# A change to a kernel

A Trainium2 kernel in raw Bass. Each change is traced through the code before it is run; then its result is given, and at the end why.

## The inputs

From the reference program:

~~~python
D_MODEL = 1024
BATCH = 1
SEQ = 256
DEPTH = 2
HEAD_DIM = 64
N_HEAD_SLOTS = D_MODEL // HEAD_DIM
MIX_WIDTH = N_HEAD_SLOTS * HEAD_DIM
HEADS_PER_MIXER = N_HEAD_SLOTS // 2
KV_HEADS = 2
GROUP = HEADS_PER_MIXER // KV_HEADS
HQ = HEADS_PER_MIXER * HEAD_DIM
KVW = KV_HEADS * HEAD_DIM
Q_BLOCK = 128
NSA_CMP_LEN = 32
NSA_CMP_STRIDE = 16
NSA_SEL_LEN = 64
NSA_SEL_TOP = 8
NSA_WINDOW = 512
NSA_FORCE = 1e4
SWA_WINDOW = 128
MOBA_BLOCK = 256
MOBA_TOP = 3
MOBA_Q_CHUNK = 32
REL_BUCKETS = 32
REL_MAX_DIST = 128
D_FF = ((8 * D_MODEL // 3 + 255) // 256) * 256
RMS_EPS = 1e-6
NEG = -1e30
AB_WIDTH = HQ + 6 * KVW + 3 * HEADS_PER_MIXER + HQ + 2 * KVW
CD_WIDTH = HQ + 2 * KVW + 3 * HQ
N_EVEN = (DEPTH + 1) // 2
N_ODD = DEPTH // 2
DEPTH_2 = 1
MIX_WIDTH_2 = D_MODEL
ATTN_WIDTH = MIX_WIDTH_2 // 2
N_Q_HEADS = ATTN_WIDTH // HEAD_DIM
N_KV_HEADS = 2
KV_WIDTH = N_KV_HEADS * HEAD_DIM
TOK_WIDTH = MIX_WIDTH_2 - ATTN_WIDTH
N_TOK_HEADS = TOK_WIDTH // HEAD_DIM
CHUNK = 128
def setup_inputs(seed=0):
    out = dict(first_inputs(seed))
    for name, value in second_inputs(seed + 1).items():
        if name != "x":
            out[name + "_2"] = value
    return out
def setup_inputs(seed=0):
    import zlib
    import numpy as np
    out = dict(_drawn_inputs(seed))
    spreads = {}
    factors = {'swa_sinks': 8.0,
     'b_ada_2': 5.744,
     'g_norm1_2': 5.083,
     'g_q_2': 8.0,
     'g_k_2': 8.0,
     'g_tok_v_2': 8.0,
     'b_s_2': 8.0,
     'g_attn_out_2': 7.397,
     'g_tok_out_2': 7.247,
     'g_norm2_2': 5.274,
     'b_conv_2': 8.0}
    for name, (base, spread) in spreads.items():
        noise = np.random.default_rng([zlib.crc32(name.encode()), seed]).standard_normal(out[name].shape)
        drawn = base * np.exp(spread * noise) if base else spread * noise
        out[name] = __import__('jax').numpy.asarray(drawn.astype(out[name].dtype))
    for name, factor in factors.items():
        out[name] = (out[name] * factor).astype(out[name].dtype)
    return out
~~~

## The kernel

This version passes the check below. Parts that the changes do not touch are left out, as marked.

~~~python
import math
from contextlib import ExitStack
import numpy as np
import concourse.bass as bass
from concourse import mybir
F32 = mybir.dt.float32
F32R = mybir.dt.float32r
ALU = mybir.AluOpType
ACT = mybir.ActivationFunctionType
AX = mybir.AxisListType.X
P = 128
D = 1024
KT = D // P
S = 256
QT = S // P
HD = 64
H = 8
G = 2
FF = 2816
FT = FF // P
REL = 32
NCMP, CLEN, CSTR = 15, 32, 16
EPS = 1e-6
BIG = 1e30
UW = 1024
COPIES = 16
RING = 6
MW = 3 * D
HW = S + 2
# ... lines 30 to 33 left out
for _name, _n in (("ab", AB_UNITS), ("f0", FFN_UNITS), ("cd", CD_UNITS), ("f1", FFN_UNITS),
                  ("sb", SB_UNITS), ("f2", FFN_UNITS)):
# ... lines 36 to 38 left out
CONST = {}
_c = 0
for _name, _n in (("ident", P), ("ones", P), ("cmpmask", QT * 16), ("rowvalid", QT), ("select", P), ("headmask", H),
                  ("blockones", P), ("rot", P), ("tri", P), ("neg1", P), ("cos", S), ("sin", S),
                  ("stickmask", 3 * P)):
# ... lines 44 to 62 stand in the diff
                      ("f0", ((2, SCALE), (2, SHIFT), (1, GATE), (3, SCALE), (3, SHIFT))),
# ... lines 64 to 69 left out
    JOBS_END[_name] = len(JOBS)
# ... lines 71 to 76 left out
def shape_constants():
    c = np.zeros((P, CONST_COLS), np.float32)
    def put(name, a):
        at, n = CONST[name]
# ... lines 81 to 122 left out
    rel = np.zeros((REL + 2, 768), np.float32)
    rel[rel_bucket(far), np.arange(512)] = -1.0
# ... lines 125 to 129 left out
        self.sem, self.n, self.i, self.per = sem, 0, None, 0
# ... lines 131 to 142 left out
def build_program(nc, A):
    with ExitStack() as ctx:
        def sb(name, shape, dt=F32):
            return ctx.enter_context(nc.sbuf_tensor(name, shape, dt))
        def sem(name):
            return ctx.enter_context(nc.semaphore(name))
        x = sb("x", [P, KT, S])
        hH = sb("hH", [P, KT, HW], F32R)
        hL = sb("hL", [P, KT, HW], F32R)
        raw = sb("raw", [P, RING, UW])
        wH = sb("wH", [P, RING, UW], F32R)
        wL = sb("wL", [P, RING, UW], F32R)
        modbuf = sb("modbuf", [P, 4, D])
        crow = sb("crow", [P, 2, D])
# ... lines 157 to 159 left out
        vt = sb("vt", [P, QT, 5, P])
        strips = sb("strips", [P, 8, S, 2])
        wst = strips[:, 0:2, :, :].rearrange("p a s j -> p (a s j)").rearrange("p (h c) -> p h c", h=H)
        bc = sb("bc", [P, QT, 16, H])
        otok = sb("otok", [P, QT, D])
        tt = otok[:, :, :].rearrange("p q (k s) -> p (q k) s", s=S)
        cw = otok[:, :, :].rearrange("p q n -> p (q n)").rearrange("p (l e) -> p l e", e=HD)
        sn = sb("sn", [P, 2, 512])
        pr = sb("pr", [P, 2, 512])
        pt = sb("pt", [P, 2, 512])
        sq = sb("sq", [P, 2, 512])
        lnms = sb("lnms", [P, S])
        rstd = sb("rstd", [P, S])
        aH = sb("aH", [P, 4, S], F32R)
        aL = sb("aL", [P, 4, S], F32R)
        gwH = sb("gwH", [P, KT, 24], F32R)
        gwL = sb("gwL", [P, KT, 24], F32R)
        con = sb("con", [P, CONST_COLS])
        par = sb("par", [P, PARAM_COLS])
        mv = sb("mv", [P, 6, KT])
        sc1 = sb("sc1", [P, 6, KT])
# ... lines 181 to 197 left out
        bank = [ctx.enter_context(nc.psum_tensor(f"bank{i}", [P, 512], F32)) for i in range(8)]
# ... lines 199 to 201 left out
        def param(name, rows=P):
            at, n = PARAM[name]
            return par[0:rows, at:at + n]
        def strip(n, cols=slice(0, S)):
            return strips[:, n // 2, cols, n % 2]
        ident, ones = const("ident"), const("ones")
        normw = param("normw").rearrange("p (n k) -> p n k", k=KT)
        modb = param("modb").rearrange("p (m j) -> p m j", j=24)
# ... lines 210 to 213 left out
        rel = strips[0:REL + 2, 0:2, :, :].rearrange("p a s j -> p (a s j)")[:, 0:768]
        hot_cmp = proj[:, 9:13, :].rearrange("p a s -> p (a s)")
        par_landed = sem("par_landed")
        con_landed = sem("con_landed")
        x_landed = [sem(f"x_landed{i}") for i in range(2)]
        rel_landed = sem("rel_landed")
        hot_landed = sem("hot_landed")
        raw_full = [sem(f"raw_full{i}") for i in range(RING)]
        hi_ready = [sem(f"hi_ready{i}") for i in range(3)]
        lo_ready = [sem(f"lo_ready{i}") for i in range(3)]
        unit_used = [sem(f"unit_used{i}") for i in range(3)]
# ... lines 225 to 227 left out
        mod_used = sem("mod_used")
        c_landed = sem("c_landed")
        shift_psum = sem("shift_psum")
        kc_zero = sem("kc_zero")
        cw_landed = sem("cw_landed")
        table_half = sem("table_half")
# ... lines 234 to 236 left out
        misc_psum = sem("misc_psum")
        misc_taken = sem("misc_taken")
        sq_ready = sem("sq_ready")
        pair_ready = sem("pair_ready")
        sq_used = sem("sq_used")
        rstd_ready = sem("rstd_ready")
# ... lines 243 to 249 stand in the diff
        unit_scaled = sem("unit_scaled")
        proj_done = sem("proj_done")
        v_psum = sem("v_psum")
# ... lines 253 to 266 left out
        gw_ready = sem("gw_ready")
# ... lines 268 to 303 left out
        act_done = sem("act_done")
# ... lines 305 to 322 left out
        mixf_ready = sem("mixf_ready")
# ... lines 324 to 332 stand in the diff
        SCALED0 = {"cd": 0, "sb": 18}
# ... lines 334 to 380 left out
        gates_f = sq[0:24, 1, S:2 * S]
# ... lines 382 to 394 left out
        def proj_bank(phase, e):
            if phase == "ab":
                return bank[3] if e == 2 else bank[4 + AB_NUMBER[e] % 2]
            if e in (2, 3):
                return bank[e - 2]
            last = NPROJ[phase] - e
            return bank[4 + e % 2] if last > 2 or phase == "sb" else bank[4 - last]
# ... lines 402 to 414 left out
        def jobs_of(phase, t):
            if phase == "f2":
                return 0
# ... lines 418 to 428 stand in the diff
                return 16 * ((d - JOBS_END["start"]) // 2 + 1)
            return 16 * ((d - JOBS_END["ab"]) // 4 + 1)
        def job_buffer(d):
# ... lines 432 to 434 left out
            if d < JOBS_END["ab"]:
                n = (d - JOBS_END["start"]) % 2
                return modbuf[:, n, :], mod_full[n], job_value(d)
            n = (d - JOBS_END["ab"]) % 4
# ... lines 439 to 444 stand in the diff
        Y_UNIT = {"cd": BASE["cd"] + 18, "sb": BASE["sb"] + 14}
        FIDX = {"ab": 0, "f0": 1, "f1": 2, "f2": 3}
        def wait_y(eng, phase, b):
# ... lines 448 to 451 left out
            else:
                wait_unit(eng, 23 if phase == "ab" else BASE[phase] + 3 * FT - 1)
# ... lines 454 to 460 stand in the diff
        @block.sync
        def _(sp):
# ... lines 463 to 484 stand in the diff
                while Cursor.job < n:
# ... lines 486 to 522 stand in the diff
            for n in range(2):
                for g in range(G):
                    sp.dma_start(cw_values[n][g * HD:(g + 1) * HD],
                                 A["cmp_w"][1][:, n * CLEN // 2:(n + 1) * CLEN // 2]).then_inc(cw_landed, 16)
# ... lines 527 to 554 left out
            for e in range(2, SB_UNITS):
                load_unit(BASE["sb"] + e + RING)
                jobs_upto(JOBS_END["f1"] + min(KT, 2 * e // 3))
                if e == 2:
                    sp.dma_start(wst, A["w_s"]).then_inc(wst_landed, 16)
            ffn("f2")
            for b in range(4):
                sp.wait_ge(out_ready, b + 1)
                sp.dma_start(A["out"][:, 2 * b:2 * b + 2, :], tt[:, 2 * b:2 * b + 2, :]).then_inc(out_stored, 16)
# ... lines 564 to 573 stand in the diff
                pool.dma_start(strips[a:P:8].rearrange("p a s j -> p a (s j)"), diag).then_inc(strips_landed, 16)
        @block.scalar
        def _(act):
            chain = Count(act_done)
            def link(ins):
# ... lines 579 to 595 stand in the diff
                while hi.at < min(n, N_UNITS):
                    split_high(hi.at)
                    hi.at += 1
            def norm_rstd(n):
                act.wait_ge(sq_used, 4 * n + 4)
                link(nc.scalar.activation(lnms[:, :], bank[6][:, 0:S], ACT.Ln, bias=epst[:, 0:1], scale=1.0 / D))
                nc.scalar.activation(rstd[:, :], lnms[:, :], ACT.Exp, scale=-0.5).then_inc(rstd_ready, 1)
            def squares(n, ready, src):
                if n > 0:
# ... lines 605 to 626 stand in the diff
                                     ACT.Copy).then_inc(sh_ready, 1)
            def raw_high(a, k):
                act.wait_ge(x_ready, KT * (a - 1) + k + 1)
                nc.scalar.activation(hH[:, k, 0:S], x[:, k, :], ACT.Copy, scale=sc1[:, a, k:k + 1]).then_inc(hH_ready, 1)
# ... lines 631 to 650 left out
            def unit_column(phase, e, scale=1.0):
                wait_unit(act, BASE[phase] + e)
                nc.scalar.activation(ucol[:, e % 2:e % 2 + 1], proj_bank(phase, e)[:, S:S + 1], ACT.Copy,
                                     scale=scale).then_inc(ucol_ready, 1)
# ... lines 655 to 675 left out
            def ffn(phase, norm, a):
# ... lines 677 to 732 left out
                if phase == "f0":
                    act.wait_ge(c_landed, 32)
                    nc.scalar.activation(crow[:, 1, :], crow[:, 1, :], ACT.Silu).then_inc(csil_ready, 1)
# ... lines 736 to 738 left out
            nc.scalar.preload_act_table_set("natural_log_exp_and_others")
# ... lines 740 to 761 stand in the diff
                if b >= 4:
                    act.wait_ge(pt_psum, b - 3)
                for q, (lo, up) in enumerate(((0, P), (P, 3 * P))):
                    last = nc.scalar.activation(dst[:, lo:up], src[:, lo:up], ACT.Exp, bias=nm[:, b, q:q + 1],
                                                scale=-1.0, accum_out=sm[:, b, q:q + 1])
                last.then_inc(prob_ready, 1)
                if b >= 16:
                    h = ab_head(b)
                    nc.scalar.activation(sinkx[:, h, :], nm[:, b, :], ACT.Exp,
                                         bias=param("sinks")[:, h:h + 1]).then_inc(sink_exp, 1)
# ... lines 772 to 781 left out
            def ab_features_high(f):
# ... lines 783 to 786 left out
                dst = aH[:, f, :] if f < 4 else hH[:, f - 4, 0:S]
                nc.scalar.activation(dst, ab_o_bank(f)[:, 0:S], ACT.Copy).then_inc(fT_high, 1)
# ... lines 789 to 799 stand in the diff
                else:
# ... lines 801 to 808 stand in the diff
            ab_take(7)
# ... lines 810 to 983 left out
        def _(dve):
            chain = Count(dve_done)
            def link(ins):
# ... lines 987 to 1000 stand in the diff
                while lo.at < min(n, N_UNITS):
                    split_low(lo.at)
                    lo.at += 1
# ... lines 1004 to 1020 left out
            def jobs_upto(n):
                while lo.job < n:
                    do_job(lo.job)
                    lo.job += 1
            def take(name):
                dve.wait_ge(misc_psum, misc[name] + 1)
            def taken(ins):
                ins.then_inc(misc_taken, 1)
# ... lines 1029 to 1036 left out
            def norm_a(a):
# ... lines 1038 to 1040 left out
                for k in range(KT):
                    ins = V.scalar_tensor_tensor(out=tt[:, k, :], in0=x[:, k, :], scalar=scale[:, k:k + 1],
# ... lines 1043 to 1045 left out
            def add_pair(n, b):
                buf = squares_buffer(n, b)
                dve.wait_ge(sq_ready, 4 * n + b + 1)
                V.tensor_tensor(buf[:, 0:S], buf[:, 0:S], buf[:, S:2 * S], ALU.add).then_inc(pair_ready, 1)
# ... lines 1050 to 1137 left out
            def ffn(phase, m):
# ... lines 1139 to 1143 left out
                def step(t):
# ... lines 1145 to 1159 left out
                    else:
# ... lines 1161 to 1173 left out
                        for n in range(2):
                            z = sq[:, t % 2, n * S:(n + 1) * S]
                            dst = pr[:, t % 2, n * S:(n + 1) * S]
                            ins = V.scalar_tensor_tensor(out=dst[:, 0:S - 1], in0=z[:, 1:S],
# ... lines 1178 to 1203 left out
            dve.wait_ge(par_landed, 16)
            link(V.tensor_scalar(nsink[:, :], param("sinks"), -1.0, None, ALU.mult))
# ... lines 1206 to 1208 left out
            V.scalar_tensor_tensor(out=sc1[:, 4:6, :], in0=modb[:, 4:6, KT:2 * KT], scalar=1.0, in1=normw[:, 8:10, :],
                                   op0=ALU.add, op1=ALU.mult)
# ... lines 1211 to 1268 stand in the diff
                win = bass.AP(base_ap.tensor, base_ap.offset, [list(base_ap.ap[0]), [1, CLEN], [CSTR, NCMP]])
                V.tensor_tensor(pt[:, n, :].rearrange("p (l n) -> p l n", n=16)[:, :, 0:NCMP], win,
                                bcast(param("pe").unsqueeze(2), [P, CLEN, NCMP]), ALU.add).then_inc(kpe_ready, 1)
# ... lines 1272 to 1282 left out
            def ab_weigh(s):
                t, sums = ab_heads(s)[0], sm[:, 2 * s:2 * s + 2, :]
                if s < 8:
                    dve.wait_ge(prob_ready, 2 * s + 2)
                    link(V.reciprocal(sums, sums))
                    gates = gt[:, :, :].rearrange("p q (g t j) -> p t j g q", g=G, j=3)[:, t, 1 + s % 2]
                    ins = V.tensor_tensor(sums, sums, gates, ALU.mult)
# ... lines 1290 to 1313 left out
            for s in range(AB_STEPS):
# ... lines 1315 to 1340 left out
                if s == 3:
                    take("cscore")
                    for q in range(QT):
# ... lines 1344 to 1346 left out
                        ins = V.tensor_tensor(dst, src, bias, ALU.add)
# ... lines 1348 to 1383 left out
            for e in range(18):
# ... lines 1385 to 1391 stand in the diff
                take_unit("cd", e, CD_SCALE[e])
# ... lines 1393 to 1493 left out
            link(V.tensor_scalar(qgain[:, 0:1], param("gqk")[:, 0:1], 0.125, None, ALU.mult))
# ... lines 1495 to 1500 left out
                        link(V.tensor_scalar(out, src, param("gqk")[:, 1:2], None, ALU.mult))
# ... lines 1502 to 1548 left out
            for q in range(QT):
                ins = V.tensor_tensor(otok[:, q, 0:512].rearrange("p (h d) -> p h d", d=HD),
# ... lines 1551 to 1582 left out
        @block.tensor
# ... lines 1584 to 1591 stand in the diff
                return mm(out, lhs_l, rhs_h, start=False, stop=stop, skip_group_check=True)
            def misc_free(name):
                if misc[name] > 0:
                    pe.wait_ge(misc_taken, misc[name])
            def sum_square(n, b):
                if b == 0 and n >= 1:
                    pe.wait_ge(rstd_ready, n)
# ... lines 1599 to 1608 left out
            def norm_sums(name):
                for b in range(4):
                    sum_square(NORMS.index(name), b)
            def project(phase, e):
# ... lines 1613 to 1616 left out
                slot = p % RING
# ... lines 1618 to 1710 left out
            def keep_clock(bk, n):
                for _ in range(n):
                    mm(bk[:, 384:512], ident, ones, start=True, stop=True, skip_group_check=True)
            def ffn(phase, a):
# ... lines 1715 to 1732 left out
                def down(t, i=None):
# ... lines 1734 to 1736 left out
                    slot = p % RING
# ... lines 1738 to 1759 left out
            def scores(a, h, qtile, ktile):
                r = slice((h // 4) * HD, (h // 4 + 1) * HD)
                q, k = proj[r, qtile + h % 4, :], proj[r, ktile, :]
                bk = bank[4 + slot_of(a)]
# ... lines 1764 to 1820 stand in the diff
                misc_free(name)
                win = pt[:, n, :].rearrange("p (l n) -> p l n", n=16)
# ... lines 1823 to 1834 left out
            def ab_project(e):
                n = AB_NUMBER[e]
                if n >= 2:
                    pe.wait_ge(proj_done, n - 1)
                unit_ready(e)
                slot = e % RING
# ... lines 1841 to 1870 stand in the diff
                if s == 0:
# ... lines 1872 to 1892 left out
            def ab_pv(s):
                t, _, _, vcol = ab_heads(s)
# ... lines 1895 to 1902 left out
                cols = [slice(i * HD, (i + 1) * HD) for i in range(2)]
# ... lines 1904 to 1915 left out
            def ab_out(e):
# ... lines 1917 to 1923 left out
                slot = e % RING
                for m in range(KT):
                    last = three(bank[2 + m // 2][:, (m % 2) * S:(m % 2 + 1) * S], wH[:, slot, m * P:(m + 1) * P],
                                 wL[:, slot, m * P:(m + 1) * P], high, low, kt == 0 and m % 2 == 0, kt == 7)
# ... lines 1928 to 1953 stand in the diff
                if s == 3:
                    misc_free("cscore")
# ... lines 1956 to 2000 left out
            def stick_z(h):
# ... lines 2002 to 2005 left out
                    pe.wait_ge(zabs_ready, h)
# ... lines 2007 to 2013 stand in the diff
                    pe.wait_ge(proj_done, PROJ0["cd"] + 15)
# ... lines 2015 to 2225 left out
    wga = w[:, cuts["ga"]:cuts["ga"] + 24]
# ... lines 2227 to 2258 left out
        put("modb", tiles(a["mod_b"][m // 2, m % 2]), at=24 * m)
    put("modb", tiles(a["b_ada_2"][0]), at=96)
    put("normw", tiles(a["norm_w"].reshape(-1)))
    put("normw", tiles(a["g_norm1_2"][0]), at=64)
    put("normw", tiles(a["g_norm2_2"][0]), at=72)
    put("normw", tiles(a["g_final_2"]), at=80)
    put("gout", tiles(a["g_attn_out_2"][0]))
    put("gout", tiles(a["g_tok_out_2"][0]), at=4)
    put("gqk", np.tile(a["g_q_2"][0], 2)[:, None])
    put("gqk", np.tile(a["g_k_2"][0], 2)[:, None], at=1)
    put("gtokv", np.tile(a["g_tok_v_2"], (P, 1)))
    put("sinks", np.tile(a["swa_sinks"], (P, 1)))
# ... lines 2271 to 2284 left out
        cols = matrices[m][:, j * P:(j + 1) * P]
        mods[n] = cols.reshape(KT, P, P).transpose(1, 0, 2).reshape(P, D) if n in ON_TENSOR else cols.T
    consts, hot_cmp, rel = shape_constants()
# ... lines 2288 to 2305 left out
    aps["table"] = nc.dram_tensor("bias_table", (P, 1024), F32, kind="Internal").ap()
# ... lines 2307 to 2311 left out
~~~

## The check

Each version is built for the chip and then run in the instruction-level simulator with its race detector on. The run must end, and the outputs must be finite and agree with the reference within bounds. A version can fail by a data race, a semaphore race, a deadlock, NaN or inf, wrong values, a read of memory that it has not written, or a refusal by the build. The simulator fills memory that was never written with NaN and refuses most reads of bytes that still belong to an earlier tile.

## Change 1, to the kernel above

~~~diff
--- before.py
+++ after.py
@@ -44,19 +44,20 @@
     CONST[_name] = (_c, _n)
     _c += _n
 CONST_COLS = _c
+CONST_START = CONST["cmpmask"][0]
 CONST_FIRST = CONST["blockones"][0]
 PARAM = {}
 _c = 0
-for _name, _n in (("c", KT), ("modb", 6 * 24), ("normw", 11 * KT), ("relblock", 32),
-                  ("sinks", H), ("wga", KT * 24), ("pe", CLEN), ("gout", 8), ("gqk", 2),
+for _name, _n in (("c", KT), ("modb", 6 * 24), ("normw", 11 * KT), ("sinks", H),
+                  ("relblock", 32), ("wga", KT * 24), ("pe", CLEN), ("gout", 8), ("gqk", 2),
                   ("gtokv", HD), ("conv", FT * 8), ("bs", 4 * P)):
     PARAM[_name] = (_c, _n)
     _c += _n
 PARAM_COLS = _c
-PARAM_FIRST = PARAM["pe"][0]
+PARAM_FIRST = PARAM["relblock"][0]
 SHIFT, SCALE, GATE = range(3)
 MODS = [(0, part * KT + k) for k in range(KT) for part in (SCALE, SHIFT)]
-ON_TENSOR = [2 * k + 1 for k in (1, 3, 5, 6, 7)]
+ON_TENSOR = [2 * KT - 1]
 JOBS = [job for n, job in enumerate(MODS) if n not in ON_TENSOR]
 JOBS_END = {"start": len(JOBS)}
 for _name, _parts in (("ab", ((1, SCALE), (1, SHIFT), (0, GATE))),
@@ -243,7 +244,10 @@
         x_ready = sem("x_ready")
         y_ready = sem("y_ready")
         sh_ready = sem("sh_ready")
-        hf_ready = sem("hf_ready")
+        warm_ready = sem("warm_ready")
+        unit_full = [sem(f"unit_full{i}") for i in range(6)]
+        xr_ready = sem("xr_ready")
+        row_ready = sem("row_ready")
         hH_ready = sem("hH_ready")
         h_ready = sem("h_ready")
         ucol_ready = sem("ucol_ready")
@@ -324,9 +328,9 @@
         mixH_ready = sem("mixH_ready")
         out_ready = sem("out_ready")
         out_stored = sem("out_stored")
-        PAIRED = [1, 3, 5, 7, 10]
+        PAIRED = [0, 1, 3, 5, 7, 10]
         NORMS = ["A0", "B0", "A1", "B1", "A2", "B2", "A3", "B3", "A4", "A5", "A6"]
-        MISC = ["table", "gates", "bc", "gatesT", "cmpk", "cmpv", "vrep", "cscore"]
+        MISC = ["table", "bc", "gates", "gatesT", "cmpk", "cmpv", "vrep", "cscore"]
         misc = {name: i for i, name in enumerate(MISC)}
         PROJ0 = {"ab": 0, "cd": 13, "sb": 31}
         NPROJ = {"ab": 13, "cd": 18, "sb": 14}
@@ -418,11 +422,16 @@
             return 2 if t < 16 else TAIL_JOBS[t]
         strips_flat = strips[:, :, :, :].rearrange("p a s j -> p (a s j)")
         proj_flat = proj[:, :, :].rearrange("p a b -> p (a b)")
-        start_slots = [raw[:, 4, :], raw[:, 5, :], modbuf[:, 0, :], modbuf[:, 1, :], modbuf[:, 2, :], modbuf[:, 3, :],
-                       vt[:, :, :, :].rearrange("p q a b -> p (q a b)")[:, 0:D], proj_flat[:, 0:D], proj_flat[:, D:2 * D],
-                       strips_flat[:, D:2 * D], strips_flat[:, 2 * D:3 * D], strips_flat[:, 3 * D:4 * D],
-                       sn[:, :, :].rearrange("p a b -> p (a b)"), pr[:, :, :].rearrange("p a b -> p (a b)"),
-                       modbuf[:, 0, :], modbuf[:, 2, :]]
+        start_units = [vt[:, :, :, :].rearrange("p q a b -> p (q a b)")[:, 0:D], sn[:, :, :].rearrange("p a b -> p (a b)"),
+                       pr[:, :, :].rearrange("p a b -> p (a b)")]
+        start_values = modbuf[:, 1:4, :]
+        start_units += [start_values[:, c, :] for c in range(3)]
+        start_slots = [raw[:, q, :] for q in range(RING)]
+        start_slots += [modbuf[:, 0, :], proj_flat[:, 0:D], proj_flat[:, D:2 * D], strips_flat[:, D:2 * D],
+                        strips_flat[:, 2 * D:3 * D], raw[:, 2, :], raw[:, 3, :], raw[:, 4, :], raw[:, 5, :],
+                        strips_flat[:, 3 * D:4 * D]]
+        raw_freed = [1, 2, 12, 13, 14, 15]
+        warm = rstd[:, 0:P]
         ON_VECTOR = [n for n in range(2 * KT) if n not in ON_TENSOR]
         def job_value(d):
             if d < JOBS_END["ab"]:
@@ -439,6 +448,8 @@
             return modbuf[:, n, :], job_full[n], job_value(d)
         def cls(p):
             return p % 3, p // 3 + 1
+        def split_count(p):
+            return p // 3 - 1
         def wait_unit(eng, p):
             c, n = cls(p)
             eng.wait_ge(unit_used[c], n)
@@ -454,7 +465,9 @@
         def bcast(ap, shape):
             return ap.broadcast_to(shape)
         def squares_buffer(n, b):
-            return pr[:, b - 2, :] if n > 0 and b >= 2 else sq[:, b % 2, :]
+            if b >= 2:
+                return pr[:, b - 2, :] if n > 0 else pt[:, b - 2, :]
+            return sq[:, b, :]
         def wait_mods(eng, m, *parts):
             eng.wait_ge(mod_used, max(JOBS_DONE[m, part] for part in parts))
         block = ctx.enter_context(nc.Block())
@@ -463,22 +476,28 @@
             def load_unit(p):
                 if p >= N_UNITS:
                     return
-                c, n = cls(p)
+                c = p % 3
                 slot = p % RING
-                if p >= RING:
-                    sp.wait_ge(lo_ready[c], n - 2)
+                if p >= 2 * RING:
+                    sp.wait_ge(lo_ready[c], split_count(p - RING))
+                else:
+                    sp.wait_ge(mod_used, raw_freed[slot])
                 sp.dma_start(raw[:, slot, :], A["weights"][p]).then_inc(raw_full[slot], 16)
             def load_job(d):
                 if d >= JOBS_END["ab"] + 4:
                     sp.wait_ge(mod_used, d - 3)
                 elif d >= JOBS_END["start"] + 2:
                     sp.wait_ge(mod_used, d - 1)
+                else:
+                    sp.wait_ge(unit_used[d - JOBS_END["start"]], 1)
                 dst, landed, _ = job_buffer(d)
                 sp.dma_start(dst, A["mods"][d + len(ON_TENSOR)]).then_inc(landed, 16)
             def load_start_job(q):
-                if q >= 14:
-                    sp.wait_ge(mod_used, ON_VECTOR.index((2, 4)[q - 14]) + 1)
+                if 11 <= q < 15:
+                    sp.wait_ge(mod_used, q - 8)
                 sp.dma_start(start_slots[q], A["mods"][q]).then_inc(start_full[q], 16)
+            def load_start_unit(e):
+                sp.dma_start(start_units[e], A["weights"][e]).then_inc(unit_full[e], 16)
             class Cursor:
                 job = JOBS_END["start"]
             def jobs_upto(n):
@@ -486,37 +505,36 @@
                     load_job(Cursor.job)
                     Cursor.job += 1
             sp.dma_start(par[:, 0:PARAM_FIRST], A["params"][:, 0:PARAM_FIRST]).then_inc(par_landed, 16)
+            sp.dma_start(con[:, 0:CONST_START], A["consts"][:, 0:CONST_START]).then_inc(con_landed, 16)
+            sp.dma_start(rel, A["rel"]).then_inc(rel_landed, 16)
             for half in range(2):
                 ks = slice(half * KT // 2, (half + 1) * KT // 2)
                 sp.dma_start(x[:, ks, :], A["xT"][:, ks, :]).then_inc(x_landed[half], 16)
-                if half == 0:
-                    sp.dma_start(crow[:, 0, :], bass.AP(A["c"].tensor, 0, [[0, P], [1, D]])).then_inc(c_landed, 16)
+            sp.dma_start(crow[:, 0, :], bass.AP(A["c"].tensor, 0, [[0, P], [1, D]])).then_inc(c_landed, 16)
             load_start_job(0)
-            sp.dma_start(con[:, 0:CONST_FIRST], A["consts"][:, 0:CONST_FIRST]).then_inc(con_landed, 16)
+            load_start_unit(0)
             load_start_job(1)
-            load_unit(0)
+            load_start_unit(1)
+            load_start_job(15)
             load_start_job(2)
+            load_start_unit(2)
             load_start_job(3)
-            load_unit(1)
-            load_start_job(4)
-            load_start_job(5)
-            sp.dma_start(rel, A["rel"]).then_inc(rel_landed, 16)
-            load_start_job(6)
-            load_start_job(7)
-            load_unit(2)
-            for q in (8, 9, 10, 11, 12, 13, 15, 14):
+            for e in range(3, 6):
+                load_start_unit(e)
+            for q in range(4, 15):
                 load_start_job(q)
-            load_unit(3)
+            load_unit(6)
             sp.dma_start(hot_cmp, A["hot_cmp"]).then_inc(hot_landed, 16)
-            for p in range(4, RING):
-                load_unit(p)
             sp.dma_start(par[:, PARAM_FIRST:], A["params"][:, PARAM_FIRST:]).then_inc(par_landed, 16)
-            for p in range(6, 8):
-                load_unit(p)
+            sp.dma_start(con[:, CONST_START:CONST_FIRST], A["consts"][:, CONST_START:CONST_FIRST]).then_inc(con_landed, 16)
+            load_unit(7)
+            load_unit(8)
+            load_unit(9)
+            sp.wait_ge(unit_used[2], 2)
             sp.wait_ge(h_ready, KT)
             for g in range(G):
                 sp.dma_start(cw[g * HD:(g + 1) * HD], A["cmp_w"][0]).then_inc(cw_landed, 16)
-            for p in range(8, 12):
+            for p in range(10, 12):
                 load_unit(p)
             jobs_upto(JOBS_END["start"] + 2)
             sp.wait_ge(misc_psum, misc["bc"] + 1)
@@ -564,10 +582,12 @@
             sp.wait_ge(out_stored, 64)
         @block.gpsimd
         def _(pool):
+            nc.gpsimd.memset(warm, 1.0).then_inc(warm_ready, 1)
             nc.gpsimd.memset(kc[:, :, :], 0.0).then_inc(kc_zero, 1)
             nc.gpsimd.memset(epst[:, :], EPS).then_inc(eps_ready, 1)
             pool.wait_ge(table_out, 16)
-            pool.wait_ge(h_ready, KT)
+            pool.wait_ge(mod_used, JOBS_END["start"])
+            pool.wait_ge(shift_psum, 1)
             for a in (0, 4, 1, 5, 2, 6, 3, 7):
                 diag = bass.AP(A["table"].tensor, 2 * (P - 1 - a),
                                [[8 * 1024 - 2 * 8, COPIES], [1024, 8], [1, 2 * S]])
@@ -579,17 +599,17 @@
                 chain.inc(ins)
                 act.wait_ge(chain.sem, chain.now())
             class Cursor:
-                at = 0
+                at = RING
             hi = Cursor()
             def split_high(p, i=None):
                 c, n = cls(p)
                 slot = p % RING
                 if i is None:
-                    act.wait_ge(raw_full[slot], 16 * (p // RING + 1))
-                    if p >= RING:
+                    act.wait_ge(raw_full[slot], 16 * (p // RING))
+                    if p >= 2 * RING:
                         act.wait_ge(unit_used[c], n - 2)
                 else:
-                    act.wait_ge(raw_full[slot], i * 16 + 16 * (p // RING + 1))
+                    act.wait_ge(raw_full[slot], i * 16 + 16 * (p // RING))
                     act.wait_ge(unit_used[c], i * 2 + (n - 2))
                 nc.scalar.activation(wH[:, slot, :], raw[:, slot, :], ACT.Copy).then_inc(hi_ready[c], 1)
             def split_upto(n):
@@ -605,22 +625,26 @@
                     act.wait_ge(sq_used, 4 * n)
                 for b in range(4):
                     ready(b)
-                    if n == 0 and b >= 2:
-                        act.wait_ge(sq_used, b - 1)
                     nc.scalar.activation(squares_buffer(n, b), src(b), ACT.Square).then_inc(sq_ready, 1)
             def norm_a(a):
                 n = NORMS.index(f"A{a}")
                 squares(n, lambda b: act.wait_ge(x_landed[b // 2], 16) if a == 0 else act.wait_ge(x_ready, KT * (a - 1) + 2 * b + 2),
                         lambda b: xfl[:, b * 512:(b + 1) * 512])
                 norm_rstd(n)
-            def first_high(k):
-                act.wait_ge(hf_ready, k + 1)
+            def first_row(k):
+                act.wait_ge(xr_ready, k // 2 + 1)
+                act.wait_ge(mod_used, ON_VECTOR.index(2 * k) + 1)
                 if 2 * k + 1 in ON_TENSOR:
                     act.wait_ge(shift_psum, ON_TENSOR.index(2 * k + 1) + 1)
-                    link(nc.scalar.activation(mv[:, 0, k:k + 1], bank[7][:, k * HD:k * HD + 1], ACT.Identity,
+                    link(nc.scalar.activation(mv[:, 0, k:k + 1], bank[6][:, S:S + 1], ACT.Identity,
                                               bias=modb[:, 0, k:k + 1]))
-                nc.scalar.activation(hH[:, k, 0:S], tt[:, k, :], ACT.Identity,
-                                     bias=mv[:, 0, k:k + 1]).then_inc(hH_ready, 1)
+                else:
+                    act.wait_ge(mod_used, ON_VECTOR.index(2 * k + 1) + 1)
+                nc.scalar.activation(tt[:, k, :], tt[:, k, :], ACT.Identity, bias=mv[:, 0, k:k + 1],
+                                     scale=sc1[:, 0, k:k + 1]).then_inc(row_ready, 1)
+            def first_high(k):
+                act.wait_ge(row_ready, k + 1)
+                nc.scalar.activation(hH[:, k, 0:S], tt[:, k, :], ACT.Copy).then_inc(hH_ready, 1)
             def shift_high(a):
                 wait_mods(act, a, SHIFT)
                 nc.scalar.activation(hH[:, :, S:HW], bcast(mv[:, a, :].unsqueeze(2), [P, KT, 2]),
@@ -740,22 +764,20 @@
             act.wait_ge(par_landed, 16)
             act.wait_ge(eps_ready, 1)
             norm_a(0)
-            first_high(0)
-            split_upto(2)
-            first_high(1)
-            nc.scalar.activation(gwH[:, :, :].rearrange("p k n -> p (k n)"), param("wga"),
-                                 ACT.Copy).then_inc(gw_ready, 1)
-            first_high(2)
-            split_upto(3)
-            first_high(3)
+            first_row(0)
             act.wait_ge(misc_psum, misc["table"] + 1)
             for n in range(2):
-                nc.scalar.activation(pt[:, n, :], bank[n][:, :], ACT.Copy).then_inc(misc_taken if n else table_half, 1)
+                nc.scalar.activation(pt[:, n, :], bank[(2, 7)[n]][:, :],
+                                     ACT.Copy).then_inc(misc_taken if n else table_half, 1)
+            first_high(0)
+            for k in range(1, 7):
+                first_row(k)
+                first_high(k)
             act.wait_ge(table_half, 1)
             act.wait_ge(misc_taken, misc["table"] + 1)
             act.dma_start(A["table"], pt[:, :, :].rearrange("p a b -> p (a b)")).then_inc(table_out, 16)
-            for k in range(4, KT):
-                first_high(k)
+            first_row(7)
+            first_high(7)
             def ab_exp(b):
                 src, dst = ab_neg_tile(b), ab_prob_tile(b)
                 act.wait_ge(neg_ready, b + 1)
@@ -789,11 +811,13 @@
             def ab_take(e):
                 n = AB_NUMBER[e]
                 take_proj("ab", e, proj[:, AB_TILE[n], :], -0.125 if AB_TILE[n] >= 5 else 1.0)
-            split_upto(4)
-            for e in range(3):
+            split_upto(7)
+            for e in range(2):
                 ab_take(e)
-                split_upto(5 + e)
-            split_upto(9)
+            act.wait_ge(par_landed, 32)
+            nc.scalar.activation(gwH[:, :, :].rearrange("p k n -> p (k n)"), param("wga"),
+                                 ACT.Copy).then_inc(gw_ready, 1)
+            ab_take(2)
             for q in range(QT):
                 if q == 0:
                     act.wait_ge(v_psum, 1)
@@ -801,8 +825,9 @@
                     wait_unit(act, 5)
                 nc.scalar.activation(vt[:, q, 0:3, :], bank[q][:, 0:384].rearrange("p (c n) -> p c n", c=3),
                                      ACT.Copy).then_inc(vab_ready, 1)
+            split_upto(10)
+            ab_take(6)
             split_upto(11)
-            ab_take(6)
             act.wait_ge(misc_psum, misc["gatesT"] + 1)
             nc.scalar.activation(small[:, 0:48], bank[7][:, 0:48], ACT.Exp, scale=-1.0).then_inc(misc_taken, 1)
             split_upto(12)
@@ -987,14 +1012,14 @@
                 chain.inc(ins)
                 dve.wait_ge(chain.sem, chain.now())
             class Cursor:
-                at = 0
+                at = RING
                 job = 0
             lo = Cursor()
             V = nc.vector
-            def split_low(p, i=None):
-                c, n = cls(p)
+            def split_low(p):
+                c = p % 3
                 slot = p % RING
-                dve.wait_ge(hi_ready[c], n if i is None else i * 2 + n)
+                dve.wait_ge(hi_ready[c], split_count(p))
                 V.tensor_tensor(wL[:, slot, :], raw[:, slot, :], wH[:, slot, :].bitcast(F32),
                                 ALU.subtract).then_inc(lo_ready[c], 1)
             def split_upto(n):
@@ -1211,58 +1236,45 @@
             V.tensor_tensor(gw1[:, 0:4, :], modb[:, 0:4, 2 * KT:24], nw[:, :, 1], ALU.mult)
             V.tensor_copy(gw1[:, 4:6, :], modb[:, 4:6, 2 * KT:24])
             link(V.tensor_copy(mv[:, :, :], modb[:, :, 0:KT]))
-            def first_rows(k):
-                dve.wait_ge(mod_used, ON_VECTOR.index(2 * k) + 1)
-                V.scalar_tensor_tensor(out=tt[:, k, :], in0=x[:, k, :], scalar=sc1[:, 0, k:k + 1],
-                                       in1=rstd[:, :], op0=ALU.mult, op1=ALU.mult).then_inc(hf_ready, 1)
+            def first_norm(b):
+                V.tensor_tensor(tt[:, 2 * b:2 * b + 2, :], x[:, 2 * b:2 * b + 2, :],
+                                bcast(rstd[:, :].unsqueeze(1), [P, 2, S]), ALU.mult).then_inc(xr_ready, 1)
             def first_low(k):
                 dve.wait_ge(hH_ready, k + 1)
-                V.scalar_tensor_tensor(out=hL[:, k, 0:S], in0=tt[:, k, :], scalar=mv[:, 0, k:k + 1],
-                                       in1=hH[:, k, 0:S].bitcast(F32), op0=ALU.add, op1=ALU.subtract
-                                       ).then_inc(h_ready, 1)
+                V.tensor_tensor(hL[:, k, 0:S], tt[:, k, :], hH[:, k, 0:S].bitcast(F32),
+                                ALU.subtract).then_inc(h_ready, 1)
+            for b in range(4):
+                add_pair(0, b)
+            jobs_upto(1)
+            dve.wait_ge(rstd_ready, 1)
+            first_norm(0)
             jobs_upto(2)
-            dve.wait_ge(rstd_ready, 1)
-            first_rows(0)
-            split_upto(1)
+            first_norm(1)
+            jobs_upto(3)
+            first_norm(2)
+            first_norm(3)
+            jobs_upto(4)
             first_low(0)
-            jobs_upto(3)
-            first_rows(1)
-            split_upto(2)
-            jobs_upto(4)
             first_low(1)
-            jobs_upto(5)
-            first_rows(2)
-            jobs_upto(6)
-            dve.wait_ge(gw_ready, 1)
-            V.tensor_tensor(gwL[:, :, :].rearrange("p k n -> p (k n)"), param("wga"),
-                            gwH[:, :, :].rearrange("p k n -> p (k n)").bitcast(F32), ALU.subtract).then_inc(gw_ready, 1)
-            first_low(2)
-            first_rows(3)
-            split_upto(3)
-            jobs_upto(7)
-            first_low(3)
-            jobs_upto(8)
-            first_rows(4)
-            jobs_upto(9)
-            first_low(4)
-            first_rows(5)
-            jobs_upto(10)
-            first_low(5)
-            first_rows(6)
-            jobs_upto(11)
+            jobs_upto(JOBS_END["start"])
+            for k in range(2, 6):
+                first_low(k)
+            split_upto(7)
             first_low(6)
-            first_rows(7)
             first_low(7)
-            split_upto(4)
-            take("gates")
-            taken(V.tensor_copy(gates_f, bank[7][0:24, 0:S]))
-            split_upto(5)
             take("bc")
+            dve.wait_ge(con_landed, 32)
             link(V.tensor_scalar(bc[:, :, :, :].rearrange("p q n h -> p (q n h)"), bank[2][:, 0:S], -1.0, None,
                                  ALU.mult))
             cmask = bcast(const("cmpmask").rearrange("p (q n) -> p q n", q=QT).unsqueeze(3), [P, QT, 16, H])
             taken(V.tensor_tensor(bc[:, :, :, :], bc[:, :, :, :], cmask, ALU.add))
-            split_upto(6)
+            dve.wait_ge(gw_ready, 1)
+            V.tensor_tensor(gwL[:, :, :].rearrange("p k n -> p (k n)"), param("wga"),
+                            gwH[:, :, :].rearrange("p k n -> p (k n)").bitcast(F32), ALU.subtract).then_inc(gw_ready, 1)
+            split_upto(8)
+            take("gates")
+            taken(V.tensor_copy(gates_f, bank[7][0:24, 0:S]))
+            split_upto(9)
             def compressed_input(e, n):
                 dve.wait_ge(proj_done, e + 1)
                 base_ap = proj[:, e, :]
@@ -1385,7 +1397,7 @@
                 if e == 16:
                     neg_scores(24, MOBA_ORDER[0])
                 if e == 17:
-                    dve.wait_ge(con_landed, 32)
+                    dve.wait_ge(con_landed, 48)
                     stick_in(0)
                     values(VALUES["cd"][16])
                     break
@@ -1584,8 +1596,8 @@
         def _(pe):
             mm = nc.tensor.matmul
             def unit_ready(p, i=None):
-                c, n = cls(p)
-                pe.wait_ge(lo_ready[c], n if i is None else i * 2 + n)
+                n = split_count(p)
+                pe.wait_ge(lo_ready[p % 3], n if i is None else i * 2 + n)
             def three(out, lhs_h, lhs_l, rhs_h, rhs_l, start, stop):
                 mm(out, lhs_h, rhs_h, start=start, stop=False, skip_group_check=True)
                 mm(out, lhs_h, rhs_l, start=False, stop=False, skip_group_check=True)
@@ -1764,57 +1776,68 @@
                 mm(bk[:, 0:P], q[:, 0:P], k[:, 0:P], start=True, stop=True, skip_group_check=True)
                 mm(bk[:, P:3 * P], q[:, P:2 * P], k, start=True, stop=True,
                    skip_group_check=True).then_inc(scores_psum, 1)
-            pe.wait_ge(par_landed, 16)
             def shift_product(q):
-                k = MODS[q][1]
                 pe.wait_ge(start_full[q], 16)
                 for n in range(KT):
-                    last = mm(bank[7][:, k * HD:(k + 1) * HD], start_slots[q][:, n * P:(n + 1) * P],
+                    last = mm(bank[6][:, S:S + HD], start_slots[q][:, n * P:(n + 1) * P],
                               bcast(cvec[:, n:n + 1], [P, HD]), start=(n == 0), stop=(n == KT - 1),
                               skip_group_check=True)
                 last.then_inc(shift_psum, 1)
-            def first_products(e, ks):
-                if ks[0] == 0:
-                    unit_ready(e)
-                for k in ks:
-                    pe.wait_ge(h_ready, k + 1)
-                    cols = slice(k * P, (k + 1) * P)
-                    last = three(proj_bank("ab", e)[:, 0:S], wH[:, e, cols], wL[:, e, cols], hH[:, k, 0:S], hL[:, k, 0:S],
-                                 k == 0, k == KT - 1)
-                if ks[-1] == KT - 1:
+            def first_columns(e, k):
+                if k == 0:
+                    pe.wait_ge(unit_full[e], 16)
+                pe.wait_ge(row_ready, k + 1)
+                last = mm(proj_bank("ab", e)[:, 0:S], start_units[e][:, k * P:(k + 1) * P], tt[:, k, :],
+                          start=(k == 0), stop=(k == KT - 1), skip_group_check=True)
+                if k == KT - 1:
                     last.then_inc(unit_used[e], 1)
+            def first_values(k):
+                if k == 0:
+                    for e in range(3, 6):
+                        pe.wait_ge(unit_full[e], 16)
+                cols = slice(k * P, (k + 1) * P)
+                for q in range(QT):
+                    out = bank[q][:, 0:384].rearrange("p (c n) -> p c n", c=3)
+                    row = tt[:, k, q * P:(q + 1) * P]
+                    if q == 0 or k < KT - 1:
+                        last = mm(out, row, start_values[:, :, cols], start=(k == 0), stop=(k == KT - 1),
+                                  skip_group_check=True)
+                        if k == KT - 1:
+                            last.then_inc(v_psum, 1)
+                    else:
+                        for c in range(3):
+                            mm(out[:, c], row, start_values[:, c, cols], start=False, stop=True,
+                               skip_group_check=True).then_inc(unit_used[c], 1)
+            pe.wait_ge(warm_ready, 1)
+            for _ in range(5):
+                mm(bank[0][:, 384:512], warm, warm, start=True, stop=True, skip_group_check=True)
             pe.wait_ge(con_landed, 16)
-            norm_sums("A0")
-            keep_clock(bank[2], 8)
-            shift_product(3)
-            first_products(0, (0,))
-            first_products(0, (1,))
-            first_products(1, (0, 1))
             pe.wait_ge(rel_landed, 16)
             for half in range(2):
-                out = bank[half][:, :].rearrange("p (n j) -> p n j", j=2)
+                out = bank[(2, 7)[half]][:, :].rearrange("p (n j) -> p n j", j=2)
                 for j in range(2):
                     last = mm(out[:, :, j], rel[:, 512 + j * P:512 + (j + 1) * P], rel[:, half * S:(half + 1) * S], start=True, stop=True,
                               skip_group_check=True)
             last.then_inc(misc_psum, 1)
-            first_products(0, (2,))
-            first_products(1, (2,))
-            shift_product(7)
+            norm_sums("A0")
+            keep_clock(bank[0], 12)
+            pe.wait_ge(par_landed, 16)
             for e in range(2):
-                first_products(e, (3,))
-            first_products(2, (0, 1, 2, 3))
+                first_columns(e, 0)
+            pe.wait_ge(rstd_ready, 1)
+            shift_product(15)
+            first_columns(2, 0)
+            keep_clock(bank[0], 3)
             for e in range(3):
-                first_products(e, (4,))
-            shift_product(11)
-            for e in range(3):
-                first_products(e, (5,))
-            shift_product(13)
-            for e in range(3):
-                first_products(e, (6,))
-            shift_product(15)
-            keep_clock(bank[2], 4)
-            for e in range(3):
-                first_products(e, (7,))
+                first_columns(e, 1)
+            first_values(0)
+            first_values(1)
+            misc_free("bc")
+            keep_clock(bank[2], 6)
+            for k in range(2, KT):
+                for e in range(3):
+                    first_columns(e, k)
+                first_values(k)
             def compress(name, n):
                 pe.wait_ge(cw_landed, 32 if n == 0 else 96)
                 pe.wait_ge(kpe_ready, n + 1)
@@ -1841,30 +1864,11 @@
                 H3 = wH[:, slot, :].rearrange("p (k n) -> p k n", k=KT)
                 L3 = wL[:, slot, :].rearrange("p (k n) -> p k n", k=KT)
                 for k in range(KT):
+                    if e == RING:
+                        pe.wait_ge(h_ready, k + 1)
                     last = three(proj_bank("ab", e)[:, 0:S], H3[:, k], L3[:, k], hH[:, k, 0:S], hL[:, k, 0:S], k == 0,
                                  k == KT - 1)
                 last.then_inc(unit_used[e % 3], 1)
-            def ab_values():
-                for c in range(3):
-                    unit_ready(3 + c)
-                for q in range(QT):
-                    out = bank[q][:, 0:384].rearrange("p (c n) -> p c n", c=3)
-                    for k in range(KT):
-                        cols = slice(k * P, (k + 1) * P)
-                        h, l = hH[:, k, q * P:(q + 1) * P], hL[:, k, q * P:(q + 1) * P]
-                        mm(out, h, wH[:, 3:6, cols], start=(k == 0), stop=False, skip_group_check=True)
-                        mm(out, l, wH[:, 3:6, cols], start=False, stop=False, skip_group_check=True)
-                        if q == 0 or k < KT - 1:
-                            last = mm(out, h, wL[:, 3:6, cols], start=False, stop=(k == KT - 1), skip_group_check=True)
-                        else:
-                            for c in range(3):
-                                last = mm(out[:, c], h, wL[:, 3 + c, cols], start=False, stop=True,
-                                          skip_group_check=True)
-                                if c < 2:
-                                    last.then_inc(unit_used[c], 1)
-                    if q == 0:
-                        last.then_inc(v_psum, 1)
-                last.then_inc(unit_used[2], 1)
             def ab_scores(s):
                 t, qt, kt, _ = ab_heads(s)
                 pe.wait_ge(proj_done, AB_NUMBER[{5: 7, 9: 12}[qt - t] + t] + 1)
@@ -1928,26 +1932,26 @@
                     if kt == 7 and m in (1, 3, 5):
                         last.then_inc(y_ready, 1)
                 last.then_inc(unit_used[e % 3], 1)
-            pe.wait_ge(hH_ready, KT)
-            pe.wait_ge(gw_ready, 2)
-            for k in range(KT):
-                last = three(bank[7][0:24, 0:S], gwH[:, k], gwL[:, k], hH[:, k, 0:S], hL[:, k, 0:S], k == 0, k == KT - 1)
-            last.then_inc(misc_psum, 1)
             pe.wait_ge(hot_landed, 16)
+            pe.wait_ge(par_landed, 32)
             hot = hot_cmp.rearrange("p (g q) -> p g q", g=4)
             for q in range(QT):
                 for g in range(4):
                     last = mm(bank[2][:, q * P + g * 32:q * P + (g + 1) * 32], hot[:, g, q * P:(q + 1) * P],
                               param("relblock"), start=True, stop=True, skip_group_check=True)
             last.then_inc(misc_psum, 1)
-            ab_values()
             ab_project(6)
+            pe.wait_ge(gw_ready, 2)
+            for k in range(KT):
+                last = three(bank[7][0:24, 0:S], gwH[:, k], gwL[:, k], hH[:, k, 0:S], hL[:, k, 0:S], k == 0, k == KT - 1)
+            last.then_inc(misc_psum, 1)
+            ab_project(7)
             misc_free("gatesT")
             for q in range(QT):
                 last = nc.tensor.transpose(bank[7][:, q * 24:(q + 1) * 24], gates_f[:, q * P:(q + 1) * P],
                                            const("ident", 24)[:, 0:24])
             last.then_inc(misc_psum, 1)
-            ab_project(7)
+            pe.wait_ge(con_landed, 32)
             for s in range(AB_STEPS):
                 if s < 12:
                     ab_scores(s)
@@ -2007,7 +2011,7 @@
                 mm(bk[:, 0:S], k[:, 0:P], q, start=True, stop=True, skip_group_check=True)
                 mm(bk[:, S:3 * P], k[:, P:S], q[:, P:S], start=True, stop=True,
                    skip_group_check=True).then_inc(z_psum, 1)
-            pe.wait_ge(con_landed, 32)
+            pe.wait_ge(con_landed, 48)
             base = BASE["cd"]
             for e in range(18):
                 if e == 16:
~~~

### Trace

**1. Hunks in order.**
- Constants: `CONST_START` splits `con` at `cmpmask`. `relblock` moves behind `sinks`, and `PARAM_FIRST` becomes the start of `relblock`. `ON_TENSOR` is `[15]`, so `JOBS_END["start"]` is 15.
- Semaphores: `hf_ready` goes; `warm_ready`, six `unit_full`, `xr_ready` and `row_ready` come.
- `PAIRED` gains 0; `MISC` puts `bc` before `gates`.
- Units 0..5 load unsplit into `vt`, `sn`, `pr` and `modbuf[1:4]`. Start jobs get new slots; `warm` is `rstd[:, 0:P]`.
- `split_count`; norm 0 squares use `pt` for b>=2.
- SP: new load order and waits. Pool: warm memset, new waits before the strips DMA.
- ACT: `first_row`, table from banks 2 and 7, split cursor at 6, `gwH` later.
- DVE: `first_norm`, new `first_low`, new order.
- PE: fp32 `first_columns` and `first_values`, shift product in `bank[6][:, S:S+HD]`, `ab_values` removed, `con_landed` waits of 32 and 48.

**2. Start slots.** `start_slots` has 6+5+4+1 = 16 entries. Job 11 reuses raw 2; `sp.wait_ge(mod_used, q - 8)` gives 3, so job 2 is done. Jobs 12, 13, 14 wait for 4, 5, 6, which cover jobs 3, 4, 5 in raw 3, 4, 5. Then `raw_freed = [1, 2, 12, 13, 14, 15]`: unit 6 waits for job 0, unit 7 for job 1, units 8 to 11 for jobs 11 to 14. All exact. Slot 15 is `strips_flat[:, 3D:4D]`, while `rel` ends at flat 768, below D, so these are disjoint. Pool's strip DMAs wait for `mod_used` 15 and `shift_psum` 1, covering slots 9, 10 and 15; `table_out` follows the matmuls that read `rel`.

**3. Split counters.** p=6, 7, 8 give `split_count` 1, p=9 gives 2, p=12 gives 3. Both cursors start at 6, so `hi_ready[0]` and `lo_ready[0]` reach 1 for unit 6. `raw_full[0]` is 16 at p=6 and 32 at p=12, matching `16 * (p // RING)`. Unit 12's load waits `lo_ready[0] >= split_count(6)` = 1. ACT writes `wH` for p=12 after `unit_used[0] >= 3`: `first_columns` gives 1, `first_values` gives 2, `ab_project(6)` gives 3. Consistent.

**4. Does `load_job` overwrite a live value unit?** Job 16 goes to `modbuf[1]`, which holds unit 3, and waits only `unit_used[1] >= 1`; that is reached by `first_columns(1, 7)` before `first_values(7)`. Alone this would race. SP has already executed `sp.wait_ge(unit_used[2], 2)`, though, and that second increment is on the final value matmul (q=1, k=7, c=2). The Trainium skill's TensorE page states that matmuls complete in program order, so every `modbuf` read is over. The same wait protects `tt` from the `cw` DMA into `otok`; `h_ready` 8 covers the DVE and, through `hH_ready`, ACT.

**5. Startup for a cycle.** PE: warm, `con_landed` 16, `rel_landed`, table (`misc_psum` 1), norm sums. These need pairs: DVE runs `add_pair(0, b)` first, and ACT's squares for norm 0 no longer wait for `sq_used`. ACT then sets `rstd_ready`. DVE does job 0, `first_norm(0)` (`xr_ready` 1), then job 1. `first_row(0)` needs `xr_ready` 1 and `mod_used` 2: met. A middle trip, k=4: `xr_ready` 3, `mod_used` 9 and 10; DVE does all 15 jobs after `first_low(1)`, which needs only `first_row(1)` and `mod_used` 4. The last, k=7: `xr_ready` 4, `mod_used` 15, `shift_psum` 1. The shift product needs `start_full[15]`, loaded without a wait. No cycle appears.

**6. Operands.** `first_norm` writes pairs of `tt` rows; ACT rewrites them in place; PE reads after `row_ready`, and `first_low` after `hH_ready`. The result is x·rstd·scale+shift, then high and low parts. A 384-column moving operand fits one bank. Both matmul operands are fp32.

**7. PSUM bits.** `keep_clock(bank[0], ...)` with `start=True` clears the bits of bank 0. Would it break the value sum? Its last call in the start phase stands before `first_values(0)`; the next warming uses bank 2 after `misc_free("bc")`, which waits for the table copies. In bank 6 the shift product starts only after `rstd_ready` 1, so the norm sum has been read. It occupies columns 256 to 319. ACT reads column 256 after `shift_psum`.

**8. Shared buffers.** Squares 2 and 3 in `pt` are consumed before `sq_used` 4, which precedes ACT's table copies into `pt`. PE's warm read of `rstd` precedes `sq_used`, hence ACT's write. ACT writes `vt` after `v_psum` 1, behind all `first_columns(0, k)` reads in PE order. For q=1 it waits for unit 5, `unit_used[2] >= 2`. The `proj` slots 7 and 8 are read before `mod_used` 15, which precedes any `ab_take`.

**9. Misc order.** PE posts table 1, bc 2, gates 3, gatesT 4. DVE takes bc, then gates. `misc_free("gatesT")` waits for 3, freeing both banks 2 and 7. SP's `misc["bc"] + 1` is now 2 and still follows the read of `hot_cmp`. Where `cw_values` lies is left out.

**10. Later cycle check.** bc needs hot and `par_landed` 32. `ab_project(6)` has n=3 and needs `proj_done` 2: ACT takes 0 and 1 first. It also needs unit 6 low, made before `first_low(6)`. Gates need `gw_ready` 2: ACT's high part after `par_landed` 32, then DVE's after bc. `ab_project(7)` needs `proj_done` 3 and unit 7 low; ACT's `split_upto(10)` needs raw 7 to 9, which SP loads before its `h_ready` wait. All advance.

**11. Semaphores with several DMAs.** The Trainium skill's DMA page warns that two DMAs in flight can jointly fill a count. The second `par` DMA follows `mod_used` waits that imply `par_landed` 16 was seen. The second `con` DMA follows `mod_used >= 3`, which implies `rstd_ready` and so PE's `con_landed` 16. The third `con` DMA is left out; its order against the second cannot be read. Readers of `cmpmask` wait for 32, and `relblock` and `wga` readers wait for `par_landed` 32.

**12. Weighing.** No printed line fails. The riskiest new access is job 16's DMA over unit 3 in `modbuf[1]`, closed by `sp.wait_ge(unit_used[2], 2)`. Remaining risk lies in omitted lines: the third `con` DMA, the pair counting in `sum_square`, and `cw_values`. The forecast is a pass.

Verdict before the run: it passes the check (chance of passing: 80 in 100).

### Result

The version passed the check. It also gave the right result on a Trainium2 chip.

## Why change 1 passed

A near version failed with a data race:

~~~text
PsumBankConflict: PSUM bank conflict (core 0): Activation READ(bank6) and the earlier PE WRITE(bank6) both use PSUM bank 6, partitions 0-31, and nothing orders them: the earlier instruction is PE instruction #52 and engine Activation is only synchronized with PE instructions through #35.
Prior Instruction I-5217 :  PE Matmult out=[dt.float32@bank6_set+384:[[512, 128], [1, 128]]] in=[dt.float32@con_set+128:[[1834, 128], [1, 128]], dt.float32@con_set:[[1834, 128], [1, 128]]] start_tensor_calc=True stop_tensor_calc=True tile_size=(128, 128) tile_position=(0, 0) 
[cut]
~~~

From that version to this one:

~~~diff
--- before.py
+++ after.py
@@ -1833,5 +1833,6 @@
             first_values(0)
             first_values(1)
-            keep_clock(bank[6], 6)
+            misc_free("bc")
+            keep_clock(bank[2], 6)
             for k in range(2, KT):
                 for e in range(3):
@@ -1932,5 +1933,4 @@
                         last.then_inc(y_ready, 1)
                 last.then_inc(unit_used[e % 3], 1)
-            misc_free("bc")
             pe.wait_ge(hot_landed, 16)
             pe.wait_ge(par_landed, 32)
~~~

The easiest break is PE's clock-warming between `first_values(1)` and the k=2 columns. Banks 2 and 6 are both read by ACT: bank 6 holds the shift product, read in `first_row(7)` from `bank[6][:, S:S+1]`, and bank 2 holds half of the table.

The near version ran `keep_clock(bank[6], 6)`. Its six matmuls write `bk[:, 384:512]`, the printed `bank6_set+384`. Counting PE matmuls, with one per norm sum inferred from PAIRED: 5 warm, 4 table, 4 sums, 12 warming, 2 columns and 8 shift make #35, where `shift_psum` rises. Then 1+3+3+4 and six more end at #52. Both numbers match the message. ACT knows PE only through #35 when it reads for k=7, so that read is the likely partner. Disjoint columns do not help: the Trainium skill's PSUM page forbids two engines in one bank and quadrant at once.

This version writes bank 2 after `misc_free("bc")`. With `misc["bc"]` = 1 this waits for `misc_taken` 1, posted by the bank 7 copy. ACT's bank 2 copy is earlier in the same strict FIFO queue. No later ACT read of bank 2 is pending; the next contents are PE's own bc products, read by DVE after `misc_psum` 2. The moved wait makes no cycle, because the table copies need only `first_row(0)`'s inputs and `misc_psum` 1.

The trace in hindsight. The forecast was right. Step 7 decided it: it closes the bank 2 warming with `misc_free("bc")`. For bank 6 it checks only what precedes the shift product and ACT's read after `shift_psum`; it does not ask what PE writes there before ACT reads for k=7, and step 12 names `modbuf[1]` as the riskiest access instead.

Step 5 is false in "DVE does all 15 jobs after `first_low(1)`": `jobs_upto(4)` stands before `first_low(0)`, so four are done before and eleven after.

The `AB_NUMBER` values in step 10 rest on left-out lines. The pass settles for the simulator the open doubts about the third `con` DMA, `sum_square` and `cw_values`; the printed chip result is a right output only.

To carry over. When filler matmuls are added or moved to a spare PSUM bank, find each other engine's pending read anywhere in that bank, whatever its columns, and the wait that puts it before the filler.
